# A change to a kernel

A Trainium2 kernel in raw Bass. Each change is traced through the code before it is run; then its result is given, and at the end why.

## The inputs

From the reference program:

~~~python
D_MODEL = 1024
BATCH = 1
SEQ = 256
DEPTH = 2
CHUNK = 64
N_MIXERS = 2
HG_HEADS = 8
HG_KEY = 128
HG_VAL = D_MODEL // HG_HEADS
HG_KEY_TOT = HG_HEADS * HG_KEY
SW_Q_HEADS = 16
SW_KV_HEADS = 4
SW_HEAD_DIM = D_MODEL // SW_Q_HEADS
SW_GROUP = SW_Q_HEADS // SW_KV_HEADS
WINDOW = 128
WINDOW_CHUNKS = WINDOW // CHUNK
ROPE_THETA = 500000.0
ROPE_DIM = SW_HEAD_DIM // 4
D_FF = 2816
FFN_RES_WEIGHT = 0.5
NORM_EPS = 1e-6
N_ADA = 9
N_HGRN = (DEPTH + 1) // 2
N_SWA = DEPTH // 2
kernel_name = "hybrid_hgrn2_swa_sink_macaron_adaln"
_drawn_inputs = setup_inputs
def setup_inputs(seed: int = 0) -> dict:
    key = jax.random.key(seed)
    ks = jax.random.split(key, 24)
    D = D_MODEL
    def w(k, shape, fan_in):
        return jax.random.normal(k, shape, jnp.float32) * fan_in ** -0.5
    def small(k, shape, s=0.02):
        return jax.random.normal(k, shape, jnp.float32) * s
    offsets = jax.random.randint(ks[2], (BATCH, 1), 0, 64) * CHUNK
    positions = (offsets + jnp.arange(SEQ, dtype=jnp.int32)[None, :]).astype(jnp.int32)
    return {
        "x": jax.random.normal(ks[0], (BATCH, SEQ, D), jnp.float32),
        "c": jax.random.normal(ks[1], (BATCH, D), jnp.float32),
        "positions": positions,
        "ada_w": w(ks[3], (DEPTH, D, N_ADA * D), D),
        "ada_b": small(ks[4], (DEPTH, N_ADA * D)),
        "norm_g": 1.0 + small(ks[5], (DEPTH, 3, D)),
        "ffn1_w_gu": w(ks[6], (DEPTH, D, 2 * D_FF), D),
        "ffn1_w_down": w(ks[7], (DEPTH, D_FF, D), D_FF),
        "ffn2_w_gu": w(ks[8], (DEPTH, D, 2 * D_FF), D),
        "ffn2_w_down": w(ks[9], (DEPTH, D_FF, D), D_FF),
        "hg_w_in": w(ks[10], (N_HGRN, D, 2 * HG_KEY_TOT + 2 * D), D),
        "hg_lower_bounds": small(ks[11], (DEPTH + 1, HG_KEY_TOT), 0.1),
        "hg_norm_g": 1.0 + small(ks[12], (N_HGRN, D)),
        "hg_w_out": w(ks[13], (N_HGRN, D, D), D),
        "sw_w_qkv": w(ks[14], (N_SWA, D, (SW_Q_HEADS + 2 * SW_KV_HEADS) * SW_HEAD_DIM), D),
        "sw_b_qkv": small(ks[15], (N_SWA, (SW_Q_HEADS + 2 * SW_KV_HEADS) * SW_HEAD_DIM)),
        "sw_sinks": jax.random.normal(ks[16], (N_SWA, SW_Q_HEADS), jnp.float32),
        "sw_w_out": w(ks[17], (N_SWA, SW_Q_HEADS * SW_HEAD_DIM, D), SW_Q_HEADS * SW_HEAD_DIM),
        "sw_b_out": small(ks[18], (N_SWA, D)),
        "final_norm_g": 1.0 + small(ks[19], (D,)),
    }
def setup_inputs(seed=0):
    import zlib
    import numpy as np
    out = dict(_drawn_inputs(seed))
    spreads = {}
    factors = {'norm_g': 3.182,
     'hg_lower_bounds': 8.0,
     'hg_norm_g': 8.0,
     'sw_b_qkv': 5.114,
     'sw_sinks': 64.0,
     'sw_b_out': 28.519,
     'final_norm_g': 8.316}
    for name, (base, spread) in spreads.items():
        noise = np.random.default_rng([zlib.crc32(name.encode()), seed]).standard_normal(out[name].shape)
        drawn = base * np.exp(spread * noise) if base else spread * noise
        out[name] = __import__('jax').numpy.asarray(drawn.astype(out[name].dtype))
    for name, factor in factors.items():
        out[name] = (out[name] * factor).astype(out[name].dtype)
    return out
~~~

## The kernel

This version passes the check below. Parts that the changes do not touch are left out, as marked.

~~~python
from contextlib import ExitStack
import numpy as np
import concourse.bass as bass
from concourse import mybir
ALU = mybir.AluOpType
ACT = mybir.ActivationFunctionType
AX = mybir.AxisListType.X
F32 = mybir.dt.float32
F32R = mybir.dt.float32r
I32 = mybir.dt.int32
U8 = mybir.dt.uint8
P = 128
D = 1024
T = 256
KT = D // P
TG = T // P
# ... lines 17 to 25 left out
NP_HG = 4
# ... lines 27 to 42 left out
ADA_SWA = 65
# ... lines 44 to 80 left out
def hgrn_steps():
    out = []
    for w in range(18):
        if w >= 6 and (w - 6) % 3 == 0:
            out.append((w, (w - 6) // 3, "O"))
        if w >= 7 and (w - 7) % 3 == 0 and (w - 7) // 3 < NP_HG:
# ... lines 87 to 89 left out
        if 3 <= w < 15:
            p, g = (w - 3) // 3, (w - 3) % 3
            out += [(w, p, s) for s in (["D", 0, 1], [2, 3, 4], [5, 6, 7])[g]]
    return out
def trunk(nc, x, c, positions, ada_w, ada_b, norm_g, ffn1_w_gu, ffn1_w_down, ffn2_w_gu, ffn2_w_down,
# ... lines 95 to 98 left out
    with ExitStack() as ctx:
# ... lines 100 to 104 left out
        ada_raw = sb("ada_raw", [P, 2, UNIT])
# ... lines 106 to 110 left out
        mix = sb("mix", [P, KT, T])
# ... lines 112 to 133 left out
        osd = sb("osd", [P, 2 * TG])
        orstd = sb("orstd", [P, 2 * TG])
# ... lines 136 to 158 left out
        ada_step = sem("ada_step")
# ... lines 160 to 187 left out
        proj_read = sem("proj_read")
# ... lines 189 to 214 left out
        out_copied = sem("out_copied")
        stored = sem("stored")
# ... lines 217 to 220 left out
        HG_COL = [(w // 3) * 256 + (w % 3) * D if w < 12 else 3 * D + (w - 12) * 256 for w in range(16)]
        SW_COL = [D, D + 256, 0, 256, 512, 768]
# ... lines 223 to 225 left out
        def down_count(n, it, hf_):
            return 2 * UNIT_BASE[f"ffn{n}"] + ffn_job(it, f"D{hf_}") + 1
# ... lines 228 to 256 left out
        def _(sp):
            def load_unit(u, src, i=0, k=KT, free_at=None):
                slot, turn = even(u, i)
                if u < RAW:
                    if u < ADA_PE:
                        sp.wait_ge(ada_pe, u + 1)
                    else:
                        sp.wait_ge(ada_step, 8 * made(u + 2) + 8)
                else:
                    sp.wait_ge(w_lo_ready, free_at + 12 * i if free_at is not None else split_count(u - RAW))
                sp.dma_start(raw[:, slot, :].rearrange("p (k c) -> p k c", k=k), src).then_inc(raw_landed[slot], 16)
            def load_ada(a, i=0, per=0):
                if a < ADA_START:
                    dst, landed = ada_place(a)
                else:
                    before = a - 2 if a >= ADA_START + 2 else a - 4
                    sp.wait_ge(ada_step, 8 * made(before) + 8 + 8 * per * i)
                    dst, landed = ada_raw[:, a % 2, :], ada_landed[a % 2]
                src = cols(ada_w[a // 36], (a % 36) * 256 + i * 256 * per)
                sp.dma_start(dst.rearrange("p (k c) -> p k c", k=KT), src).then_inc(landed, 16)
            sp.dma_start(con[:, :], consts).then_inc(const_in, 16)
            sp.dma_start(hf[:, 0:2, :].rearrange("p a t -> p (a t)")[:, 0:448], masks).then_inc(const_in, 16)
            for layer in range(2):
                sp.dma_start(stage[0:72, layer, :], ada_b[layer].rearrange("(a b) -> a b", b=P)).then_inc(small_in, 16)
            rows = [(C_NORM, norm_g.rearrange("l s (a b) -> (l s a) b", b=P)),
# ... lines 282 to 284 left out
                    (C_BQ, sw_b_qkv[0, 0:D + 256].rearrange("(a b) -> a b", b=P)),
                    (C_BO, sw_b_out[0].rearrange("(a b) -> a b", b=P)),
                    (C_C, c[0].rearrange("(a b) -> a b", b=P))]
            for r, src in rows:
                sp.dma_start(stage[r:r + src.shape[0], 2, :], src).then_inc(small_in, 16)
            sp.dma_start(mix[:, :, :].rearrange("p (g a) t -> p g (a t)", g=TG),
                         x[0].rearrange("(g p) d -> p g d", p=P)).then_inc(x_in, 16)
            pos = positions[0:1, :].broadcast_to([P, T])
            sp.dma_start(sinb[:, :].bitcast(I32), pos).then_inc(x_in, 16)
            sp.dma_start(bv[:, :], sw_b_qkv[0:1, D + 256:D + 512].broadcast_to([P, T])).then_inc(x_in, 16)
            sp.dma_start(sink_all[:, :], sw_sinks.broadcast_to([P, 2 * KT])).then_inc(x_in, 16)
            for a in range(ADA_PE):
                load_ada(a)
                load_ada(ADA_PE + a)
            def ada_behind(n, it, i=0):
                if n == 3:
                    return [None, None]
                ada0, per = ADA_FFN[n]
                units = [(ada0 + per * it + t, i, 2 * per) for t in range(per)]
                return units + [None] * (2 - per)
            def ffn_loads(n, it, i=0):
                u = UNIT_BASE[f"ffn{n}"] + 3 * it
                free = [2 * UNIT_BASE[f"ffn{n}"] + 6 * (it - 2) + j + 1 for j in (2, 3, 7)] if it >= 2 else [None] * 3
                c0 = it * 256 + i * 512
                ada = ada_behind(n, it - 1, i) if it else behind
                load_unit(u, cols(GU[n], c0), i, free_at=free[0])
                load_unit(u + 1, cols(GU[n], c0 + DFF), i, free_at=free[1])
                if ada[0]:
                    load_ada(*ada[0])
                load_unit(u + 2, DOWN[n].rearrange("(a p) c -> p a c", p=P)[:, bass.ds(2 * it + 4 * i, 2), :], i, 2,
                          free_at=free[2])
                if ada[1]:
                    load_ada(*ada[1])
            behind = [None, None]
            def ffn_stream(n):
                first = 3 if n == 1 else 2
                for it in range(first):
                    ffn_loads(n, it)
                if n == 3:
                    load_ada(ADA_LAST)
                    load_ada(ADA_LAST + 1)
                with sp.Fori(0, (NIT - first) // 2) as i:
                    ffn_loads(n, first, i)
                    ffn_loads(n, first + 1, i)
                if n != 1:
                    ffn_loads(n, NIT - 1)
                if n == 3:
                    load_ada(ADA_LAST + 2)
                return ada_behind(n, NIT - 1)
            behind = ffn_stream(0)
            for w in range(16):
                load_unit(UNIT_BASE["hgrn"] + w, cols(hg_w_in[0], HG_COL[w]))
                if w < 2:
                    load_ada(*behind[w])
                if w in HG_ADA:
                    load_ada(ADA_HGRN + HG_ADA.index(w))
            for w in range(4):
                load_unit(UNIT_BASE["hgrn"] + 16 + w, cols(hg_w_out[0], w * 256))
            behind = [None, None]
            behind = ffn_stream(1)
            behind = ffn_stream(2)
            for w in range(6):
                load_unit(UNIT_BASE["swa"] + w, cols(sw_w_qkv[0], SW_COL[w]))
# ... lines 348 to 354 stand in the diff
                    load_ada(ADA_SWA + 3)
            behind = [None, None]
            ffn_stream(3)
            sp.wait_ge(out_copied, 2 * KT)
            sp.dma_start(out[0].rearrange("(g p) d -> p g d", p=P),
                         mix[:, :, :].rearrange("p (g a) t -> p g (a t)", g=TG)).then_inc(stored, 16)
            sp.wait_ge(stored, 16)
        q_t, k_t, f_t = m512[0:2], m512[2:4], m512[4:6]
        r_t, kl_t = m512[6], [m512[7], m512[8], m512[16]]
        v_t = m512[9:11]
        at_t = [at_0, ffn_f]
        sg_t = m512[11:13]
        o_t, osd_t = m512[13], m512[14]
        ql_t = [m512[15][:, 0, :], m512[15][:, 1, :], rstd[:, :]]
        rq_t, rk_t = m512[0:4], m512[4:6]
        vt_t, vmix_t = m512[6], m512[7]
        raw_t = m512[8:10]
        rope_t = m512[10:12]
        p_t, pt_t = m512[12:14], m512[14:16]
        rkmix_t = at_0
        Q_BANK = [3, 0, 2, 3]
        def raw_half(slot, half, kind):
            if kind == "D":
                return raw[:, slot, half * HALF:(half + 1) * HALF]
            return raw_cols(slot)[:, :, half * P:(half + 1) * P]
        def ring_half(ring, slot, kind):
            v = ring[:, slot, :]
            return v if kind == "D" else v.rearrange("p (k c) -> p k c", k=KT)
        def split_hi(act, job, unit, half, kind, i=0):
            slot, turn = even(unit, i)
            act.wait_ge(raw_landed[slot], 16 * (turn + 1))
            if job >= JOBS:
                act.wait_ge(w_used, job + 12 * i - JOBS + 1)
            nc.scalar.activation(ring_half(w_hi, job % JOBS, kind), raw_half(slot, half, kind), ACT.Copy)\
                .then_inc(w_hi_ready, 1)
        def split_lo(dve, job, unit, half, kind, i=0):
            slot = unit % RAW
            dve.wait_ge(w_hi_ready, job + 12 * i + 1)
            ins = nc.vector.tensor_tensor(ring_half(w_lo, job % JOBS, kind), raw_half(slot, half, kind),
                                          ring_half(w_hi, job % JOBS, kind).bitcast(F32), ALU.subtract)
            ins.then_inc(w_lo_ready, 1)
        def stage_jobs(b, place):
            if b == 6:
                return []
            name = POST[b]
            u = UNIT_BASE[name]
            if name.startswith("ffn"):
                jobs = [(2 * u, u, 0, "C"), (2 * u + 1, u + 1, 0, "C")] + half_jobs(int(name[3]), 0, 0)
            else:
                jobs = unit_jobs(u) + unit_jobs(u + 1)
            places = {0: {7: jobs[:2], "end": jobs[2:]},
                      2: {1: jobs[:1], 3: jobs[1:3], 5: jobs[3:]},
                      5: {1: jobs[:1], 3: jobs[1:3], 5: jobs[3:]}}.get(b, {"early": jobs[:2], "sums": jobs[2:3], 7: jobs[3:4], "end": jobs[4:]})
            return places.get(place, [])
        def shift_col(b):
            return (b // 3) * 72 + 24 * (b % 3)
        BEHIND = (1, 3, 4, 6)
        def unit_jobs(u):
            return [(2 * u, u, 0, "C"), (2 * u + 1, u, 1, "C")]
        def half_jobs(n, it, hf_):
            u = UNIT_BASE[f"ffn{n}"]
            jb = 2 * u
            if hf_ == 0:
                return [(jb + ffn_job(it, "G1"), u + 3 * it, 1, "C"), (jb + ffn_job(it, "U1"), u + 3 * it + 1, 1, "C"),
                        (jb + ffn_job(it, "D0"), u + 3 * it + 2, 0, "D")]
            jobs = []
# ... lines 421 to 423 left out
            return jobs + [(jb + ffn_job(it, "D1"), u + 3 * it + 2, 1, "D")]
# ... lines 425 to 463 left out
        def _(act):
# ... lines 465 to 516 left out
            def out_evac(m):
                act.wait_ge(out_t, 2 * m + 2)
                dst = mix[:, :, :].rearrange("p (g a) t -> p g (a t)", g=TG)[:, :, m * P:(m + 1) * P]
                nc.scalar.activation(dst, psum[m % 4][:, 0:T].rearrange("p (g t) -> p g t", g=TG), ACT.Copy)\
                    .then_inc(out_copied, 2)
# ... lines 522 to 541 left out
            def hgrn():
# ... lines 543 to 545 left out
                def proj_evac(w):
                    bank = psum[w % 4][:, :].rearrange("p (a t) -> p a t", a=2)
                    act.wait_ge(w_used, 2 * (u + w + 1))
                    if w < 12 and w % 3 == 2:
# ... lines 550 to 552 left out
                        nc.scalar.activation(v_t[p % 2][:, :, :], bank, ACT.Copy).then_inc(proj_read, 1)
# ... lines 554 to 556 left out
                    if w >= 12 or w % 3 == 0:
                        evac[0] += 1
                        if w:
                            act.wait_ge(fk_ready, min(w // 3, NP_HG))
# ... lines 561 to 565 left out
                    ins.then_inc(proj_read, 1)
                    if w < 12 and w % 3 == 1:
                        p = w // 3
                        act.wait_ge(proj_read, w + 1)
# ... lines 570 to 578 left out
                def mix_round(p):
                    act.wait_ge(gates_used, NP_HG + p + 1)
                    nc.scalar.activation(h_hi[:, 2 * p:2 * p + 2, :], mix[:, 2 * p:2 * p + 2, :], ACT.Copy)\
                        .then_inc(mix_hi, 1)
                for w in range(18):
# ... lines 584 to 586 left out
                    if w == 16:
                        act.wait_ge(w_used, 2 * (u + 16))
                        for p in range(NP_HG - 1):
# ... lines 590 to 592 left out
                    for c_, (ws, p, s) in enumerate(STEPS):
# ... lines 594 to 602 left out
                        if s == "S":
                            act.wait_ge(chain_mm, c_ + 1)
                            nc.scalar.activation(osd[:, :], chain_bank(c_)[:, 0, 0:2 * TG], ACT.Sqrt, scale=8.0,
                                                 bias=eps_t[:, 0:1]).then_inc(osd_ready, 1)
                mix_round(NP_HG - 1)
# ... lines 608 to 696 left out
        def _(pe):
# ... lines 698 to 710 left out
            xin = mix[:, :, :].rearrange("p (g a) t -> p g (a t)", g=TG)
            for m in range(KT):
                for g in range(TG):
# ... lines 714 to 717 left out
            def ada_reduce(a, step=0, i=0):
                pe.wait_ge(ada_step, 8 * made(a) + 8 * step * i + 8)
                if made(a):
                    pe.wait_ge(ada_out, made(a) + step * i)
                col = 2 * (a % 2)
                for t in range(2):
                    ins = nc.tensor.matmul(psum[ADA_BANK][:, col + t:col + t + 1],
                                           acc[:, a % 2, t * P:(t + 1) * P], ones[:, 0:1], start=True, stop=True)
                ins.then_inc(ada_sum, 1)
# ... lines 727 to 750 left out
            for a in range(ADA_PE):
                ada_product(a)
                ada_turn_row(a)
                ada_reduce(ADA_PE + a)
# ... lines 755 to 770 left out
            def down(n, it, hf_, i=0, first=False, last=False):
                u = UNIT_BASE[f"ffn{n}"]
                job = 2 * u + ffn_job(it, f"D{hf_}")
# ... lines 774 to 787 left out
            def iteration(n, it, i=0):
                for hf_ in range(2):
                    gate_up(n, it, hf_, i)
                    a, step = ada_before(n, it, hf_)
                    if a is not None:
                        ada_reduce(a, step, i)
# ... lines 794 to 797 left out
            def ffn(n):
# ... lines 799 to 806 left out
                if last is not None:
                    ada_reduce(last)
# ... lines 809 to 826 left out
            def proj_tokens(unit, bank):
                pe.wait_ge(w_lo_ready, 2 * unit + 2)
                s = (2 * unit) % JOBS
                for g in range(TG):
                    tok = slice(g * P, (g + 1) * P)
# ... lines 832 to 837 left out
            def out_part(u, b, m, ks):
                unit, t = u + m // 2, m % 2
                if 0 in ks:
                    pe.wait_ge(w_lo_ready, 2 * unit + t + 1)
                for k in ks:
                    if m == 0 or k == ks[0]:
                        pe.wait_ge(mix_lo, 4 * (b == 5) + k // 2 + 1)
                    hi, lo = w_tiles(2 * unit + t, k)
                    ins = product(y_acc(m), hi, lo, h_hi[:, k, :], h_lo[:, k, :], k == 0 and t == 0, k == KT - 1,
                                  group=True)
                if KT - 1 in ks:
                    ins.then_inc(w_used, 1)
            def hgrn():
                u = UNIT_BASE["hgrn"]
                def chain(c_, p, s):
                    if c_ >= 3:
                        _, pp, prev = STEPS[c_ - 3]
                        if prev == "O":
                            pe.wait_ge(osq_ready, pp + 1)
                        elif prev == "S":
                            pe.wait_ge(osd_ready, pp + 1)
                        elif prev == "B":
                            pe.wait_ge(o_normed, pp + 1)
                        else:
                            pe.wait_ge(chain_read_dve, sum(x_[2] not in ("O", "S", "B") for x_ in STEPS[:c_ - 2]))
                    bank = chain_bank(c_)
                    q, k = q_t[p % 2], k_t[p % 2]
                    if s == "D":
                        pe.wait_ge(gates_used, p + 1)
                        pe.wait_ge(fk_ready, p + 1)
                        for hh in range(2):
                            for g in range(TG):
                                tok = slice(g * P, (g + 1) * P)
                                ins = nc.tensor.matmul(bank[:, hh, tok], k[:, hh, tok], q[:, hh, tok],
                                                       start=True, stop=True)
                    elif s == "O":
                        pe.wait_ge(chain_read_dve, 9 * (p + 1))
                        pe.wait_ge(proj_read, 3 * p + 3)
                        v, at = v_t[p % 2], at_view(p)
                        for hh in range(2):
                            vc = slice(hh * P, (hh + 1) * P)
                            nc.tensor.matmul(bank[:, hh, :], v[:, 0, vc], at_t[p % 2][:, 2 * hh, :],
                                             start=True, stop=False, skip_group_check=True)
                            ins = nc.tensor.matmul(bank[:, hh, P:T], v[:, 1, vc], at[:, 2 * hh + 1, 0, :],
                                                   start=False, stop=True, skip_group_check=True)
                    elif s == "S":
                        pe.wait_ge(osq_ready, p + 1)
                        for g in range(2 * TG):
                            ins = nc.tensor.matmul(bank[:, 0, g:g + 1], osd_t[:, g // TG, (g % TG) * P:(g % TG + 1) * P],
                                                   inv_d[:, 0:1], start=True, stop=True)
                    elif s == "B":
                        pe.wait_ge(orstd_ready, p + 1)
                        for g in range(2 * TG):
                            ins = nc.tensor.matmul(bank[:, g // TG, (g % TG) * P:(g % TG + 1) * P],
                                                   orstd[:, g:g + 1].broadcast_to([P, P]), con[:, K_ID:K_ID + P],
                                                   start=True, stop=True)
                    else:
                        pe.wait_ge(chain_in, 8 * p + s + 1)
                        kl = k if s == 0 else kl_t[s % 3]
                        ql = ql_view(s)
                        for hh in range(2):
                            if s == 7:
                                ins = nc.tensor.matmul(bank[:, 0, hh * P:(hh + 1) * P], kl[:, hh, 0:P],
                                                       ql[:, hh, :], start=True, stop=True)
                                continue
                            for g in range(TG):
                                ins = nc.tensor.matmul(bank[:, 0, (hh * TG + g) * 64:(hh * TG + g + 1) * 64],
                                                       kl[:, hh, g * P:(g + 1) * P], ql[:, hh, g * 64:(g + 1) * 64],
                                                       start=True, stop=True)
                    ins.then_inc(chain_mm, 1)
                for w in range(18):
                    if w >= 16:
                        pe.wait_ge(proj_read, w - 3)
                        for m in (2 * w - 32, 2 * w - 31):
                            out_part(u + 16, 2, m, range(2 * NP_HG - 2))
                    if w < 16:
                        if w >= 4:
                            pe.wait_ge(proj_read, w - 3)
                        if w < 12 and w % 3 == 2:
                            proj_tokens(u + w, psum[w % 4])
                        else:
                            proj(u + w, psum[w % 4], 1, w == 0)
                    for c_, (ws, p, s) in enumerate(STEPS):
                        if ws == w:
                            chain(c_, p, s)
                    if w in HG_ADA:
                        ada_reduce(ADA_HGRN + HG_ADA.index(w))
                for m in range(4):
                    out_part(u + 16, 2, m, range(2 * NP_HG - 2, KT))
                pe.wait_ge(proj_read, 16)
                for m in range(4, KT):
                    out_part(u + 16, 2, m, range(KT))
            def swa():
                u = UNIT_BASE["swa"]
                def ring_wait(i):
                    if i < 2:
                        return
                    kind, j = RING45[i - 2]
                    if kind in "CR":
                        pe.wait_ge(rope_done, j + 1)
                    else:
                        pe.wait_ge(p_exp, 5 * (j + 1))
                def rotate(r):
                    pe.wait_ge(sw_evac, 2 * max(r, 1))
                    for what in ("C", "R") if r < 2 else ("R",):
                        ring_wait(RING_AT[(what, r)])
                        bank = psum[4 + RING_AT[(what, r)] % 2]
                        if r < 2:
                            for t in range(2):
                                c0 = K_DUP + (t if what == "C" else 2 + t) * P
                                ins = nc.tensor.matmul(bank[:, t * T:(t + 1) * T], con[:, c0:c0 + P],
                                                       raw_t[0][:, r, :], start=True, stop=True)
                        else:
                            ins = nc.tensor.matmul(bank[:, :].rearrange("p (a t) -> p a t", a=2),
                                                   con[:, K_PERM:K_PERM + P], raw_t[(r - 1) % 2][:, :, :],
                                                   start=True, stop=True)
                    ins.then_inc(rope_mm, 1)
                def scores(b):
                    jh, n = b // 4, b % 4
                    ring_wait(RING_AT[("S", b)])
                    pe.wait_ge(rope_done, 4 + 2 * jh)
                    if n == 2:
                        pe.wait_ge(k_mixed, jh + 1)
                    keys = {0: slice(0, CH), 1: slice(0, 2 * CH), 2: slice(0, 2 * CH), 3: slice(2 * CH, 4 * CH)}[n]
                    for hh in range(2):
                        if hh:
                            pe.wait_ge(s_half, b + 1)
                        for rr in range(2):
                            half = slice(64 * hh, 64 * hh + 64)
                            k = rkmix_t[half, 2 * jh + rr, keys] if n == 2 else rk_t[jh][half, rr, keys]
                            q = rq_t[2 * jh + rr][half, :, :].rearrange("p a t -> p (a t)")[:, n * P:(n + 1) * P]
                            col = (2 * rr + hh) * P
                            ins = nc.tensor.matmul(psum[s_bank(b)][:, col:col + keys.stop - keys.start], q, k,
                                                   start=True, stop=True)
                        if hh == 0:
                            ins.then_inc(s_half, 1)
                    ins.then_inc(s_mm, 1)
                def turn(b):
                    keys = CH if b % 4 == 0 else 2 * CH
                    pe.wait_ge(p_norm, b + 1)
                    if b >= 2:
                        pe.wait_ge(pt_copied, b - 1)
                    elif b == 0:
                        pe.wait_ge(ada_out, made(ADA_LAST))
                    for jj in range(4):
                        ins = nc.tensor.transpose(psum[6 + b % 2][0:keys, jj * P:(jj + 1) * P],
                                                  p_block(b)[:, jj, 0:keys], con[:, K_ID:K_ID + P])
                    ins.then_inc(pt_mm, 1)
                def outputs(b):
                    jh, n = b // 4, b % 4
                    keys = CH if n == 0 else 2 * CH
                    pe.wait_ge(pt_copied, b + 1)
                    pe.wait_ge(sw_v, 2)
                    for rr in range(2):
                        r = 2 * jh + rr
                        if n == 2:
                            v = vmix_t[:, 0, r * 64:(r + 1) * 64]
                        else:
                            v = vt_t[0:keys, n // 2, r * 64:(r + 1) * 64]
                        for hh in range(2):
                            dst = psum[r][64 * hh:64 * hh + 64, :].rearrange("p (a t) -> p a t", a=2)
                            ins = nc.tensor.matmul(dst[:, :, n * CH:(n + 1) * CH], v,
                                                   pt_block(b)[0:keys, 2 * rr + hh, :].rearrange(
                                                       "p (a t) -> p a t", a=2), start=True, stop=True)
                    ins.then_inc(o_mm, 1)
# ... lines 1003 to 1025 stand in the diff
                scores(1)
                rotate(4)
                q_tile(3, 1)
                turn(0)
                scores(2)
                rotate(5)
                for b in range(2, 9):
                    turn(b - 1)
                    outputs(b - 2)
                    if b < 7:
                        scores(b + 1)
                    if b >= 6:
                        out_part(u + 6, 5, b - 6, range(4))
                out_part(u + 6, 5, 3, range(4))
                outputs(7)
                for m in range(4):
                    out_part(u + 6, 5, m, range(4, KT))
                for m in range(4, KT):
                    out_part(u + 6, 5, m, range(KT))
            ffn(0)
            mean_squares(1)
            hgrn()
            mean_squares(2)
            ffn(1)
            mean_squares(3)
            ffn(2)
            mean_squares(4)
            swa()
            mean_squares(5)
            ffn(3)
            mean_squares(6)
            for m in range(KT):
                pe.wait_ge(hf_ready, 48 + m + 1)
                if m >= 4:
                    pe.wait_ge(out_copied, 2 * (m - 3))
                for g in range(TG):
                    ins = nc.tensor.transpose(psum[m % 4][:, g * P:(g + 1) * P], hf[:, m % 4, g * P:(g + 1) * P],
                                              con[:, K_ID:K_ID + P])
                ins.then_inc(out_t, 2)
        @block.vector
        def _(dve):
            link = [0]
            def step(ins):
                link[0] += 1
                ins.then_inc(dve_link, 1)
            def linked(ins):
                step(ins)
                dve.wait_ge(dve_link, link[0])
            nc.vector.memset(ones[:, :], 1.0).then_inc(const_set, 1)
            nc.vector.memset(inv_d[:, :], 1.0 / D).then_inc(const_set, 1)
            nc.vector.memset(eps_t[:, :], EPS).then_inc(const_set, 1)
            dve.wait_ge(const_in, 32)
            nc.vector.tensor_copy(mask_t[:, :, :].rearrange("p a b -> p (a b)"),
                                  hf[:, 0:2, :].rearrange("p a t -> p (a t)")[:, 0:448])
            for t, (dst, n) in enumerate(((adab[:, 0:72], 72), (adab[:, 72:144], 72), (vec[:, :], C_ROWS))):
                dve.wait_ge(stage_t, 3)
                nc.vector.tensor_copy(dst, psum[4][:, t * P:t * P + n]).then_inc(vec_ready, 1)
# ... lines 1083 to 1091 left out
            for t in range(2):
                half = slice(64 * t, 64 * t + 64)
                linked(nc.vector.tensor_copy(sink[half, :].rearrange("p (r h) -> p r h", h=2),
                                             sink_all[half, :].rearrange("p (r a h) -> p a r h", a=2, h=2)[:, t]))
# ... lines 1096 to 1120 left out
            def ada_finish(a, step=0, i=0):
                dve.wait_ge(ada_sum, made(a) + step * i + 1)
                col = 2 * (a % 2)
                at = bass.ds(2 * a + 2 * step * i, 2)
                nc.vector.tensor_tensor(adac[:, at], psum[ADA_BANK][:, col:col + 2], adab[:, at], ALU.add)\
                    .then_inc(ada_out, 1)
            dve.wait_ge(c_ready, 1)
            for a in range(ADA_PE, ADA_START):
# ... lines 1129 to 1135 left out
                if a > ADA_PE:
                    ada_finish(a - 1)
# ... lines 1138 to 1140 left out
            ada_finish(ADA_START - 1)
# ... lines 1142 to 1144 left out
            def stage_part(b):
# ... lines 1146 to 1177 left out
                if b in BEHIND[:3]:
                    last = ada_of(BEHIND.index(b), NIT - 1, 1)[0]
                    if last is not None:
                        ada_finish(last)
# ... lines 1182 to 1201 left out
            def ffn_half(n, it, hf_, i=0):
# ... lines 1203 to 1227 left out
                if prev is not None:
                    ada_finish(prev, prev_step, i)
# ... lines 1230 to 1242 left out
            def hgrn():
                u = UNIT_BASE["hgrn"]
                def proj_evac(w):
                    if w < 12 and w % 3:
                        return
                    dve.wait_ge(proj_read, w + 1)
# ... lines 1249 to 1251 left out
                    if w >= 12:
                        ins = nc.vector.tensor_tensor(mix[:, 2 * p:2 * p + 2, :], mix[:, 2 * p:2 * p + 2, :],
# ... lines 1254 to 1258 left out
                def make(p, s):
                    q, k, f = q_t[p % 2], k_t[p % 2], f_t[p % 2]
                    if s == "D":
# ... lines 1262 to 1288 left out
                def double(p, s):
                    if s == "D" or s == LEVELS - 1:
# ... lines 1291 to 1296 left out
                def take(c_, p, s):
# ... lines 1298 to 1309 left out
                    if s == "D":
# ... lines 1311 to 1313 left out
                        ins = nc.vector.tensor_tensor(at[:, :, 0, :],
                                                      bank.rearrange("p a (g t) -> p (a g) t", g=TG), eye, ALU.mult)
# ... lines 1316 to 1330 left out
                def normed(c_, p):
                    for hh in range(2):
                        j = 2 * p + hh
                        ins = nc.vector.scalar_tensor_tensor(out=mix[:, j, :], in0=o_t[:, hh, :],
# ... lines 1335 to 1337 left out
                def mix_rest(p):
                    dve.wait_ge(mix_hi, p + 1)
                    nc.vector.tensor_tensor(h_lo[:, 2 * p:2 * p + 2, :], mix[:, 2 * p:2 * p + 2, :],
                                            h_hi[:, 2 * p:2 * p + 2, :].bitcast(F32), ALU.subtract)\
                        .then_inc(mix_lo, 1)
                for w in range(19):
# ... lines 1344 to 1346 left out
                    if w == 16:
                        for p in range(NP_HG - 1):
# ... lines 1349 to 1371 left out
                    if one:
                        ada_finish(a)
                mix_rest(NP_HG - 1)
# ... lines 1375 to 1377 left out
            def swa():
                u = UNIT_BASE["swa"]
                def rope(r):
                    src = psum[4 + RING_AT[("C", r)] % 2][:, :].rearrange("p (a t) -> p a t", a=2) if r < 2 \
                        else raw_t[(r - 1) % 2]
                    dst = rk_t[r] if r < 2 else rq_t[r - 2]
                    cb = cosb[:, :].unsqueeze(1).broadcast_to([P, 2, T])
                    sb_ = sinb[:, :].unsqueeze(1).broadcast_to([P, 2, T])
                    dve.wait_ge(rope_mm, r + 1)
                    if r:
                        dve.wait_ge(rope_done, r)
                    nc.vector.tensor_tensor(rope_t[0][:, :, :], src[:, :, :], cb, ALU.mult)
                    linked(nc.vector.tensor_tensor(
                        rope_t[1][:, :, :], psum[r_bank(r)][:, :].rearrange("p (a t) -> p a t", a=2), sb_, ALU.mult))
                    if r < 2:
                        ins = nc.vector.tensor_tensor(dst[:, :, :], rope_t[0][:, :, :], rope_t[1][:, :, :], ALU.add)
                    else:
                        by_chunk = dst[:, :, :].rearrange("p a t -> p (a t)")\
                            .rearrange("p (n a c) -> p a n c", a=2, c=CH)
                        ins = nc.vector.tensor_tensor(
                            by_chunk, rope_t[0][:, :, :].rearrange("p a (n c) -> p a n c", c=CH),
                            rope_t[1][:, :, :].rearrange("p a (n c) -> p a n c", c=CH), ALU.add)
                    ins.then_inc(rope_done, 1)
                def evac_v():
                    dve.wait_ge(w_used, 2 * (u + 2))
                    nc.vector.tensor_tensor(
                        vt_t[:, :, :], psum[2][:, :].rearrange("p (a t) -> p a t", a=2),
                        bv[:, :].unsqueeze(1).broadcast_to([P, 2, T]), ALU.add).then_inc(sw_v, 1)
                    dve.wait_ge(sw_v, 1)
                    nc.vector.tensor_copy(vmix_t[0:64, 0, :], vt_t[0:64, 1, :])
                    nc.vector.tensor_copy(vmix_t[64:P, 0, :], vt_t[64:P, 0, :]).then_inc(sw_v, 1)
                def bound(b):
                    jh, n = b // 4, b % 4
                    keys = CH if n == 0 else 2 * CH
                    st = stat[:, b % 2, :, :]
                    dve.wait_ge(s_mm, b + 1)
                    if b >= 2:
                        dve.wait_ge(p_exp, 5 * (b - 1))
                    snk = sink[:, 4 * jh:4 * jh + 4]
                    linked(nc.vector.tensor_reduce(
                        st[:, 0, :], psum[s_bank(b)][:, :].rearrange("p (j t) -> p j t", j=4)[:, :, 0:keys], AX,
                        ALU.max))
                    linked(nc.vector.scalar_tensor_tensor(out=st[:, 1, :], in0=st[:, 0, :], scalar=0.125, in1=snk,
                                                          op0=ALU.mult, op1=ALU.max))
                    nc.vector.tensor_scalar(st[:, 2, :], st[:, 1, :], -1.0, None, ALU.mult)
                    nc.vector.tensor_tensor(st[:, 3, :], snk, st[:, 1, :], ALU.subtract).then_inc(s_max, 1)
                def norm(b):
                    keys = CH if b % 4 == 0 else 2 * CH
                    st = stat[:, b % 2, :, :]
                    dve.wait_ge(p_exp, 5 * (b + 1))
                    linked(nc.vector.tensor_tensor(st[:, 6, :], st[:, 4, :], st[:, 5, :], ALU.add))
                    linked(nc.vector.reciprocal(st[:, 7, :], st[:, 6, :]))
                    blk = p_block(b)[:, :, 0:keys]
                    nc.vector.tensor_tensor(blk, blk, st[:, 7, :].unsqueeze(2).broadcast_to([P, 4, keys]), ALU.mult)\
                        .then_inc(p_norm, 1)
                def split_unit(w):
# ... lines 1434 to 1452 stand in the diff
                rope(4)
                norm(1)
                bound(2)
                rope(5)
                for b in range(3, 9):
                    norm(b - 1)
                    if b < 8:
                        bound(b)
                    if b == 6:
                        for jp in range(2):
                            o_lo(jp)
                for jp in range(2, 4):
                    o_lo(jp)
                split_unit(8)
                split_unit(9)
            def o_lo(jp):
                dve.wait_ge(mix_hi, 4 + jp + 1)
                nc.vector.tensor_tensor(h_lo[:, 2 * jp:2 * jp + 2, :], psum[jp][:, :].rearrange("p (a t) -> p a t", a=2),
                                        h_hi[:, 2 * jp:2 * jp + 2, :].bitcast(F32), ALU.subtract).then_inc(mix_lo, 1)
            stage_part(0)
            ffn(0)
            dve.wait_ge(c_ready, 2)
            linked(nc.vector.tensor_tensor(small[:, 3, :], small[:, 0, :], small[:, 1, :], ALU.add))
            linked(nc.vector.tensor_tensor(small[:, 3, :], small[:, 3, :], small[:, 2, :], ALU.add))
            linked(nc.vector.reciprocal(small[:, 4, :], small[:, 3, :]))
            linked(nc.vector.tensor_tensor(lb[:, :], small[:, 0, :], small[:, 4, :], ALU.mult))
            nc.vector.tensor_scalar(oml[:, :], lb[:, :], -1.0, 1.0, ALU.mult, ALU.add).then_inc(lb_ready, 1)
            dve.wait_ge(c_ready, 4)
            stage_part(1)
            hgrn()
            stage_part(2)
            ffn(1)
            stage_part(3)
            ffn(2)
            stage_part(4)
            swa()
            stage_part(5)
            ffn(3)
            stage_part(6)
_INS = ["x", "c", "positions", "ada_w", "ada_b", "norm_g", "ffn1_w_gu", "ffn1_w_down", "ffn2_w_gu", "ffn2_w_down",
        "hg_w_in", "hg_lower_bounds", "hg_norm_g", "hg_w_out", "sw_w_qkv", "sw_b_qkv", "sw_sinks", "sw_w_out",
        "sw_b_out", "final_norm_g"]
def kernel(**inputs):
    import concourse.bacc as _bacc
    from concourse import mybir as _mybir
    from concourse.bass_utils import run_bass_kernel_spmd as _run
    nc = _bacc.Bacc("TRN2", target_bir_lowering=False, num_devices=1)
    arrays, args = {}, []
    for name, a in [(n, inputs[n]) for n in _INS] + list(zip(("consts", "masks"), constants())):
        a = np.ascontiguousarray(a)
        arrays[f"in_{name}_dram"] = a
        args.append(nc.dram_tensor(f"in_{name}_dram", a.shape, _mybir.dt.from_np(a.dtype), kind="ExternalInput").ap())
    out = nc.dram_tensor("out_dram", (1, T, D), _mybir.dt.float32, kind="ExternalOutput").ap()
    trunk(nc, *args, out)
    r = _run(nc, [arrays], core_ids=[0])
    return r.results[0]["out_dram"]
~~~

## The check

Each version is built for the chip and then run in the instruction-level simulator with its race detector on. The run must end, and the outputs must be finite and agree with the reference within bounds. A version can fail by a data race, a semaphore race, a deadlock, NaN or inf, wrong values, a read of memory that it has not written, or a refusal by the build. The simulator fills memory that was never written with NaN and refuses most reads of bytes that still belong to an earlier tile.

## Change 1, to the kernel above

~~~diff
--- before.py
+++ after.py
@@ -348,7 +348,7 @@
                 if w == 0:
                     load_ada(*behind[0])
                 if w in (1, 2, 5):
-                    load_ada(ADA_SWA + {1: 0, 2: 1, 5: 2}[w])
+                    load_ada(ADA_SWA + (w + 1) // 2 - 1)
             for w in range(4):
                 load_unit(UNIT_BASE["swa"] + 6 + w, cols(sw_w_out[0], w * 256))
                 if w == 0:
@@ -1003,23 +1003,23 @@
                 def q_tile(i, t):
                     proj(u + 2 + i, psum[Q_BANK[i]], 4, False, (t,))
                 proj(u, psum[0], 4, True)
-                ada_reduce(ADA_SWA)
                 proj_tokens(u + 1, psum[2])
                 rotate(0)
+                ada_reduce(ADA_SWA)
+                q_tile(0, 0)
                 rotate(1)
+                q_tile(0, 1)
                 ada_reduce(ADA_SWA + 1)
-                q_tile(0, 0)
-                q_tile(0, 1)
-                ada_reduce(ADA_SWA + 2)
                 pe.wait_ge(sw_evac, 2)
                 q_tile(1, 0)
+                rotate(2)
                 q_tile(1, 1)
-                rotate(2)
-                ada_reduce(ADA_SWA + 3)
+                ada_reduce(ADA_SWA + 2)
                 pe.wait_ge(sw_v, 1)
                 q_tile(2, 0)
                 rotate(3)
                 q_tile(2, 1)
+                ada_reduce(ADA_SWA + 3)
                 scores(0)
                 pe.wait_ge(sw_evac, 4)
                 q_tile(3, 0)
@@ -1434,19 +1434,23 @@
                     for j in unit_jobs(u + w):
                         split_lo(dve, *j)
                 for w in range(4):
+                    if w == 1:
+                        rope(0)
+                        evac_v()
                     split_unit(w + 2)
+                    if w == 1:
+                        rope(1)
                     one = ada_steps(ADA_SWA + w)
                     for k in range(KT):
                         one(k)
-                    if w == 1:
-                        rope(0)
-                        evac_v()
-                        rope(1)
-                    ada_finish(ADA_SWA + w)
-                rope(2)
+                    if w:
+                        ada_finish(ADA_SWA + w - 1)
+                    if w == 2:
+                        rope(2)
                 split_unit(6)
                 rope(3)
                 split_unit(7)
+                ada_finish(ADA_SWA + 3)
                 bound(0)
                 norm(0)
                 bound(1)
~~~

### Trace

1. The diff, hunk by hunk.
 - SP: the index of the ada load after SWA units 1, 2 and 5 changes from a table to `(w + 1) // 2 - 1`. Touches `ada_raw`, `ada_landed`.
 - PE: the `ada_reduce`, `rotate(1)`, `rotate(2)` and `q_tile` calls are reordered. Touches `ADA_BANK`, banks 3, 0, 2, ring banks 4/5, `ada_sum`, `rope_mm`.
 - DVE: `rope(0)`, `evac_v` and `rope(1)` go around the second split; `ada_finish` lags one unit; `rope(2)` moves into trip 2; the last finish follows `split_unit(7)`. Touches `acc`, `ada_out`, `rope_done`, `sw_v`.

2. SP index, by numbers.
 - The old table gave w=1 → 0, w=2 → 1, w=5 → 2.
 - The new form gives w=1: 2//2-1 = 0; w=2: 3//2-1 = 0; w=5: 6//2-1 = 2.
 - With `ADA_SWA = 65` the loads are 65, 65, 67, then `load_ada(ADA_SWA + 3)` = 68. Unit 66 is never loaded and 65 is loaded twice.

3. Where do the two loads of 65 go? `dst, landed = ada_raw[:, a % 2, :], ada_landed[a % 2]` gives slot 1 for both, assuming 65 is past `ADA_START`, as the streamed units are.
 - Before each, SP runs `sp.wait_ge(ada_step, 8 * made(before) + 8 + ...)` with before = 63 both times. The second wait is already met once the first was.
 - Between them SP issues only `load_unit(u+2)`, whose wait concerns `w_lo_ready` for an older unit. Nothing waits for `ada_landed[1]` or for the steps of 65.
 - So two DMAs write the same bytes of `ada_raw[:, 1, :]` with no order. The Trainium skill's DMA page says DMAs on one queue or engine are not ordered in completion; only the full completion semaphore orders them. No such wait stands here.

4. Does the reader fare better? DVE's `ada_steps(65)` consumes slot 1 in trip 0, after `split_unit(2)`. Its body is left out, but it must wait on `ada_landed[1]` before reading. The second load raises the same semaphore by 16 with no wait between, so that count can be filled by either transfer. The DMA page warns about two transfers in flight on one semaphore. Nothing makes the second write wait for DVE's read, since its only ada guard is unit 63.

5. What of unit 66? It belongs to slot 0. `ada_steps(66)` in DVE trip 1 needs 16 more on `ada_landed[0]` than earlier units supplied. The next load into slot 0 is 68, with before = 66: SP waits until `ada_step` reaches 8*made(66)+8. DVE waits for slot 0 to land, SP waits for DVE's steps: a cycle, reached after the double load has been issued. If the run is not stopped by then, it hangs.

6. PE order against DVE finishes. `ada_reduce(A+1)` waits `ada_out` ≥ made(A+1), that is finish(A), which DVE runs after steps A+1.
 - finish(A) needs `ada_reduce(A)`, which needs only steps A. No cycle.
 - Middle: `ada_reduce(A+2)` needs finish(A+1) and steps A+2; DVE's steps A+2 come first.
 - Last: `ada_reduce(A+3)` needs finish(A+2), at the end of trip 3. finish(A+3) precedes `bound(0)`, and `turn(0)` waits `made(ADA_LAST)`. These close.

7. `acc` slots: steps A+2 overwrite the slot of A after trip 1's finish(A), which implies PE read it. Steps A+3 follow finish(A+1). Closed by `ada_sum`.

8. Rope order: `rope(1)` waits `rope_mm` 2, from `rotate(1)`, which follows `q_tile(0, 0)` on unit u+2, split in trip 0. `rotate(2)` waits `sw_evac` 4, tile 0's evacuation, and both parts of tile 0 are issued before it. Whether ACT reaches that evacuation without needing `q_tile(1, 1)` lies in left-out lines. `rope(2)` waits `rope_mm` 3, which needs unit u+3, split in trip 1. No printed cycle.

9. Weighing. The wrong index is certain. Its earliest effect is the second DMA into `ada_raw` slot 1, unordered with the first and with DVE's reads; the hang on unit 66 comes later and is also certain if the run continues. The shared semaphore is a third face of the same fault. The forecast is a data race on `ada_raw`, with the deadlock next in line.

Verdict before the run: it fails with a data race (chance of passing: 2 in 100).

### Result

The version failed with a data race.

~~~text
RaceCondition: Single-core race (core 0)
WRITE(ada_raw) without proper synchronization with prior op WRITE(ada_raw) that updates ada_landed1 to 480, but this WRITE only waited on ada_landed1 >= 464. Both are SDMA packets (numbered per (queue, engine) ring, over the whole run, in the order their producers registered them): prior is packets on HWDGE queue of SP (qSPDynamicHW) engines 0,1,2,3,4,5,6,7,8,9,10,11,12,13,14,15 (#201 on engine 0); current is packets on HWDGE queue of SP (qSPDynamicHW) engines 0,1,2,3,4,5,6,7,8,9,10,11,12,13,14,15 (#203 on engine 0): same ring (engine 0), but no packet from #201 up to (not including) #203 carr [cut]
Prior Instruction I-505 :  SP DMACopy wait:S[ada_step]>=480 out=[dt.float32@ada_raw_set+2048:[[4096, 128], [256, 8], [1, 256]]] in=[dt.float32@in_ada_w_dram_set+9444608:[[9216, 128], [1179648, 8], [1, 256]]] queue=qSPDynamicHW mode=Copy oob_is_err=True cce_op=AluOpType.bypass single_packet=False ant_dge_precooked=True  update:S[ada_landed1]+=16
Current Instruction I-509 :  SP DMACopy wait:S[ada_step]>=480 out=[dt.float32@ada_raw_set+2048:[[4096, 128], [256, 8], [1, 256]]] in=[dt.float32@in_ada_w_dram_set+9444608:[[9216, 128], [1179648, 8], [1, 256]]] queue=qSPDynamicHW mode=Copy oob_is_err=True cce_op=AluOpType.bypass single_packet=False ant_dge_precooked=True  update:S[ada_landed1]+=16
~~~

## Trying a fix

Steps 2 and 3 found this: the new index gives 0 for `w == 2`, so I-505 and I-509 both load unit 65 into slot 1 of `ada_raw` behind the same `ada_step` wait of 480. The repair must give 0, 1, 2 for 1, 2, 5; `w // 2` does.

~~~diff
--- before.py
+++ after.py
@@ -349,5 +349,5 @@
                     load_ada(*behind[0])
                 if w in (1, 2, 5):
-                    load_ada(ADA_SWA + (w + 1) // 2 - 1)
+                    load_ada(ADA_SWA + w // 2)
             for w in range(4):
                 load_unit(UNIT_BASE["swa"] + 6 + w, cols(sw_w_out[0], w * 256))
~~~

`w // 2` gives 0, 1 and 2, so units 65 to 68 are each loaded once and the slots alternate, as in the passing kernel. The risk is the reordered part that the race hid: `q_tile` and `rotate` calls against left-out ACT lines, and `ada_finish` one unit later against the accumulator and bank columns. The printed waits close without a cycle, but the ACT order for `raw_t` and `sw_evac` is unseen. Chance of passing: 77 in 100.

The patched version passed the check.

The run confirms the one-line patch; the patched version was not run on a chip. It cures the fault: each of the four units is loaded once, so every load into a slot again follows its predecessor's use. It adds no wait and gives up nothing of the change, whose PE and DVE reordering stays. That reordering passed together with the patch, and no part of it was tested alone. No other printed place needs mending.

## Why change 1 failed

The deciding rule stands in the message and in the Trainium skill's DMA page: sharing a ring does not order two writes, and only the full completion count shows that the first has landed. Before the change, the table named each unit once, so each load into a slot waited for the steps of the unit that had used that slot last.

The two racing writes carry identical bytes, so which of them lands last would not matter on a chip. Both raise `ada_landed1`, however, so if they are in flight together a wait for its full count could pass on the second's early completions before the first has fully landed, as the DMA page warns. The same wrong index also leaves unit 66 absent, which would harm a chip: likely a hang between the DVE's landing wait and SP's `ada_step` wait before unit 68 (not run).

The trace in hindsight. Steps 2 and 3 decided it and hold; the message settles step 3's assumption that 65 takes the streamed slot, since both writes land at `ada_raw_set+2048`. One clause of step 6 is false: `ada_reduce(A)` does not need only steps A, since `pe.wait_ge(ada_out, made(a) + step * i)` also makes it wait for the finish of the unit before. That finish belongs to an earlier unit, so the step's conclusion of no cycle stands. Step 4 and the hang in step 5 rest on the left-out body of `ada_steps`. Step 9's "also certain if the run continues" is thus stronger than the print allows: the hang is likely, not run. The patched version lacks that second fault, since `w // 2` loads 66. Step 8's doubt about the ACT order is settled for the check, because the patched version keeps the reordered calls and passed.

To carry over. When a lookup table of load indices is replaced by arithmetic, evaluate the formula at every listed key; a repeated index here both rewrote a slot whose guard covers only the older unit and left another unit unloaded.
